# Two-layer transformer block: multi-head latent attention followed by gated linear attention

A Trainium2 kernel in Tile, and a series of changes to it. Each change is traced through the code, then its result is given.

The first layer projects 2304 tokens into latent queries, keys and values held in DRAM, then runs attention over 40 `steps`, each one head pair and one query chunk. The generator `maxima` computes score maxima on TensorE and VectorE ahead of use, `close` reduces them and writes the negated maximum into a row of `qs`, and `scores` adds that row before the exponential on ScalarE. The exponentials go into a nine-slot `ring`; `scores` and `burst` sum them, and `burst` multiplies them with the values into `po` and later has `finish` normalise the result. Tile orders accesses by data dependencies and by slot release, while instructions wrapped in `pe_op` also go through `tc.keep_in_program_order` once `pinned` is True. The second layer runs gated linear attention with chunked states and writes the output rows.

## The kernel

This version passes the check below. Parts that the changes do not touch are left out, as marked.

~~~python
import math
from contextlib import ExitStack
import numpy as np
import concourse.bass as bass
import concourse.tile as tile
from concourse import mybir
from concourse._compat import with_exitstack
F32 = mybir.dt.float32
F32R = mybir.dt.float32r
BF16 = mybir.dt.bfloat16
AF = mybir.ActivationFunctionType
ALU = mybir.AluOpType
AX = mybir.AxisListType
PSUM = bass.MemoryType.PSUM
DRAM = bass.MemoryType.DRAM
P = 128
D = 1024
CTX = 256
SEQ = 2048
T = CTX + SEQ
KT = D // P
NT = T // P
EPS = 1e-6
QR, KVR = 384, 256
HEADS = 16
NPAIR = HEADS // 2
CHUNKS = [(0, CTX)] + [(CTX + 512 * i, 512) for i in range(SEQ // 512)]
MLA_COLS = QR + KVR + 64 + D
SCALE = 96 ** -0.5
class K:
    def __init__(self, tc):
        self.tc = tc
        self.nc = tc.nc
    def hi(self, eng, out, in_):
        nc = self.nc
        if eng == "a":
            return nc.scalar.copy(out, in_)
        if eng == "p":
            return nc.gpsimd.tensor_scalar(out, in_, 1.0, 1.0, op0=ALU.mult, op1=ALU.mult)
        return nc.vector.tensor_copy(out, in_)
    def lo(self, eng, out, in_, h):
        e = self.nc.gpsimd if eng == "p" else self.nc.vector
        return e.tensor_tensor(out, in_, h.bitcast(F32), op=ALU.subtract)
    def mm3(self, ps, terms):
        nc = self.nc
        n = len(terms)
        for i, (ah, al, bh, bl) in enumerate(terms):
            nc.tensor.matmul(ps, ah, bh, start=(i == 0), stop=False)
            nc.tensor.matmul(ps, ah, bl, start=False, stop=False)
            nc.tensor.matmul(ps, al, bh, start=False, stop=(i == n - 1))
def modulation_block(k, layer, nb, w, wp, ps, pt, gT, shT, ng, I, sel, condT, gates, gbc_d, bufs, tag="mod_s", bias=None):
# ... lines 52 to 57 left out
    if bias is None:
        bias = wp.tile([2, 512], F32, name="mod_b", tag="mod_b", bufs=bufs)
        nc.sync.dma_start(bias, I["ada_b"][layer:layer + 1, cs].to_broadcast([2, 512]))
    m = wp.tile([P, 512], F32, name="mod_s", tag=tag, bufs=bufs)
# ... lines 62 to 78 left out
    else:
        for j in range(gates):
            pt = bank()
            nc.tensor.matmul(pt, sel[:, j * P:j * P + P], m, start=True, stop=True)
            gs = wp.tile([P, 512], F32, name="mod_g", tag="mod_g", bufs=1)
            nc.scalar.copy(gs, pt)
            nc.sync.dma_start(gbc_d[j, :, (nb - 4) * 512:(nb - 4) * 512 + 512], gs)
def modulation_load(k, layer, nb, wp, dst=None):
    ws = []
    for hf in range(2):
        w = wp.tile([P, 4, 512], F32, name="mod_w", tag="mod_w") if dst is None else dst[:, 4 * hf:4 * hf + 4]
        k.nc.sync.dma_start(w, k.I["ada_w"][layer, hf * 512:hf * 512 + 512, nb * 512:nb * 512 + 512].rearrange("(k p) n -> p k n", p=P))
        ws += [w[:, kk, :] for kk in range(4)]
    return ws
def rstd_col(k, pool, ss, n, mhalf):
    nc = k.nc
    v = pool.tile([P, 1], F32, name="rs_v", tag="rs_v")
    nc.vector.tensor_scalar(v, ss, 1.0 / n, EPS, op0=ALU.mult, op1=ALU.add)
    r = pool.tile([P, 1], F32, name="rs_r", tag="rs_r")
    nc.gpsimd.tensor_tensor(r, v, mhalf, op=ALU.pow)
    return r
def body(ctx, tc, I, out, stop=99, dbg=None):
# ... lines 101 to 103 left out
    def pool(name, bufs=2, side="left", space=None):
        kw = dict(name=name, bufs=bufs, side=side, reuse_waits="tile")
        if space is not None:
            kw["space"] = space
        return tc.tile_pool(**kw)
    dram = ctx.enter_context(tc.tile_pool(name="dram", bufs=1, space=DRAM))
    keep = ctx.enter_context(pool("keep", 1))
    ident = keep.tile([P, P], F32, name="ident")
    nc.sync.dma_start(ident, I["ident"])
    ones = keep.tile([P, P], F32, name="ones")
    nc.vector.memset(ones, 1.0)
    onesr = keep.tile([P, 2 * T // P], F32R, name="onesr")
    nc.vector.tensor_copy(onesr, ones[:, 0:2 * T // P])
    mhalf = keep.tile([P, 1], F32, name="mhalf")
    nc.vector.memset(mhalf, -0.5)
    epsc = keep.tile([P, 1], F32, name="epsc")
    nc.vector.memset(epsc, EPS)
    gT = [keep.tile([P, KT, 2], F32, name=f"gT{i}") for i in range(2)]
    shT = [keep.tile([P, KT, 2], F32, name=f"shT{i}") for i in range(2)]
    ng = [keep.tile([P, KT], F32, name=f"ng{i}") for i in range(2)]
    conds = ExitStack()
    cnd = conds.enter_context(pool("cond", 1))
    sel = cnd.tile([P, 2 * P], F32, name="sel")
    nc.sync.dma_start(sel, I["sel"])
    condT = cnd.tile([P, KT, 32], F32, name="condT")
    nc.vector.memset(condT, 0.0)
    gbc_d = [dram.tile([2, P, D], F32, name=f"gbc{i}_d") for i in range(2)]
    gate_d = dram.tile([KT, P, T], F32, name="gate_d")
    cqn_d = [dram.tile([P, 5, n], F32, name=f"cqn{c0}_d") for c0, n in CHUNKS]
    kr_d = [dram.tile([32, T], F32, name=f"kr{s}_d") for s in "hl"]
    k_d = [dram.tile([NPAIR, P, n], F32, name=f"k{c0}_d") for c0, n in CHUNKS]
    qn_d = [dram.tile([NPAIR, P, n], F32, name=f"qn{c0}_d") for c0, n in CHUNKS]
    qr_d = [dram.tile([NPAIR, 2, 32, n], F32, name=f"qr{c0}_d") for c0, n in CHUNKS]
    v_d = dram.tile([T, D], F32, name="v_d")
    y0_d = dram.tile([P, 2, 512], F32, name="y0_d")
    o_d = [dram.tile([NPAIR, P, n], F32, name=f"o{c0}_d") for c0, n in CHUNKS]
    xn_d = dram.tile([T, D], F32, name="xn_d")
    h_d = [[dram.tile([P, KT, 256], F32, name=f"h{s}{i}_d") for i in range(T // 256)] for s in "hl"]
    gq_d = dram.tile([4, P, SEQ], F32, name="gq_d")
    gk_d = dram.tile([4, P, T], F32, name="gk_d")
    gg_d = [dram.tile([4, P, T], F32, name=f"gg{s}_d") for s in "fb"]
    gv_d = dram.tile([T, 4, 256], F32, name="gv_d")
    gg8_d = dram.tile([SEQ, 4, 256], F32, name="gg8_d")
    on_d = dram.tile([SEQ, 4, 256], F32, name="on_d")
    pend = []
    def defer(f, n=3):
        pend.append([n, f])
    def tick(n=1):
        for p_ in pend:
            p_[0] -= n
        while pend and pend[0][0] <= 0:
            pend.pop(0)[1]()
    def store(dst, src, n=1):
        defer(lambda: nc.scalar.dma_start(dst, src), n)
    LAT = QR + KVR + 64
    w1a = ExitStack()
    wap = w1a.enter_context(pool("w1a", 1, "right"))
    wa_ = [wap.tile([P, KT, LAT], F32R, name=f"wa{s}", tag=f"wa{s}") for s in "hl"]
# ... lines 162 to 164 left out
    def w_in(dst, c0, n, ws, kt):
        nc.sync.dma_start(ws[:, :n], I["mla_w_in"][kt * P:kt * P + P, c0:c0 + n])
        def parts():
            k.hi("a" if c0 == 0 else "p", dst[0][:, kt, :], ws[:, :n])
            k.lo("p" if c0 == 0 and kt % 2 else "v", dst[1][:, kt, :], ws[:, :n], dst[0][:, kt, :])
        return parts
    with pool("p1", 2) as sp, pool("ps1", 2, space=PSUM) as psp:
        crow = sp.tile([16, P], F32, name="crow", tag="tab", bufs=1)
        nc.sync.dma_start(crow[0:8], I["c"][0].rearrange("(k p) -> k p", p=P))
        nc.sync.dma_start(crow[8:16], I["c_ctx"].rearrange("(k p) -> k p", p=P))
        nrow = sp.tile([16, P], F32, name="nrow", tag="rb", bufs=1)
        nc.sync.dma_start(nrow, I["norm_g"].rearrange("l (k p) -> (l k) p", p=P))
        pt = psp.tile([P, 512], F32, name="ptr", tag="ptr")
# ... lines 178 to 183 left out
        mb = [sp.tile([2, D], F32, name="mb", tag="xt", bufs=4) for _ in range(2)]
# ... lines 185 to 187 left out
        for i, s in enumerate("hl"):
            t = wpool.tile([P, 2, KT, 512], F32, name=f"mw{i}", tag=f"wb{s}")
# ... lines 190 to 193 left out
        parts = [w_in(wa_, 0, LAT, sp.tile([P, D], F32, name="ws", tag="h2", bufs=10), kt) for kt in range(KT)]
        blocks = []
        for nb in order:
            pm = [psp.tile([P, 512], F32, name="pj", bufs=4) for _ in range(2)]
# ... lines 198 to 206 left out
        wb_ = [wpool.tile([P, KT, D], F32R, name=f"wb{s}", tag=f"wb{s}") for s in "hl"]
        gn = wpool.tile([P, 5], F32, name="gn")
        nc.sync.dma_start(gn[:, 0:3], I["mla_q_norm"].rearrange("(k p) -> p k", p=P))
        nc.sync.dma_start(gn[:, 3:5], I["mla_kv_norm"].rearrange("(k p) -> p k", p=P))
        def kv_weights():
            wu = [wap.tile([P, 4 * D + 2 * CTX], F32R, name=f"wu{s}", tag=f"wa{s}") for s in "hl"]
            w2 = [t[:, 0:4 * D].rearrange("p (f c) -> p f c", f=2) for t in wu]
            for hf in (1, 0):
                for f in range(2):
                    ws = wst.tile([P, D], F32, name="ws", tag="ws")
# ... lines 217 to 220 left out
            ws = wst.tile([P, D], F32, name="ws", tag="ws")
# ... lines 222 to 227 left out
        for ci, (c0, n) in enumerate(CHUNKS):
# ... lines 229 to 233 left out
            if ci == 0:
                for kt in range(KT):
                    w_in(wb_, LAT, D, wst.tile([P, D], F32, name="ws", tag="ws"), kt)()
            tab = sp.tile([64, 512], F32, name="tab", bufs=1)
            nc.sync.dma_start(tab[:, :n], I["tabk"][:, c0:c0 + n])
            raw = sp.tile([P, 5, 512], F32, name="raw", bufs=1)
            sq = sp.tile([P, 2, 512], F32, name="sq", bufs=1)
            for (w0, m, what) in groups:
# ... lines 242 to 246 left out
                ps = psp.tile([P, 512], F32, name="pj", bufs=4)
# ... lines 248 to 251 left out
                if what == "kr":
                    t1 = sp.tile([32, 512], F32, name="kt1", tag="s2")
                    t2 = sp.tile([32, 512], F32, name="kt2", tag="s2")
# ... lines 255 to 257 left out
                    kh = sp.tile([32, 512], F32R, name="kh", tag="g")
                    kl = sp.tile([32, 512], F32R, name="kl", tag="g")
# ... lines 260 to 263 left out
                elif isinstance(what, int):
# ... lines 265 to 268 left out
                    else:
                        s2 = sp.tile([P, 512], F32, name="s2", tag="s2")
                        nc.scalar.activation(s2[:, :n], ps[:, :n], AF.Square)
                        nc.gpsimd.tensor_tensor(sq[:, j, :n], sq[:, j, :n], s2[:, :n], op=ALU.add)
                    if what == 4:
                        for j, fs in ((0, range(3)), (1, range(3, 5))):
                            pss = psp.tile([P, 512], F32, name="pss", bufs=1)
                            nc.tensor.matmul(pss[:, :n], ones, sq[:, j, :n], start=True, stop=True)
                            rb = sp.tile([P, 512], F32, name="rb", tag="rb", bufs=1)
# ... lines 278 to 282 left out
                else:
                    g = sp.tile([P, 512], F32, name="g", tag="g")
# ... lines 285 to 295 left out
    wqh = wqp.tile([P, 3, D + 512], F32R, name="wqh")
    wql = wqp.tile([P, 3, D + 512], F32R, name="wql")
    cq3 = {}
    def load_c3(ci):
        n = CHUNKS[ci][1]
        cq = wqp.tile([P, 3, 512], F32, name="cq3", bufs=1)
        nc.sync.dma_start(cq[:, :, :n], cqn_d[ci][:, 0:3, :])
        return cq
    def q_weights(f, sp):
        for u in range(2):
            ws = sp.tile([P, 768], F32, name="ws3")
            cs = slice(768 * u, 768 * u + 768)
            nc.sync.dma_start(ws, I["mla_w_uq"][f * P:f * P + P, cs])
            k.hi("p", wqh[:, f, cs], ws)
            k.lo("v", wql[:, f, cs], ws, wqh[:, f, cs])
    with pool("p2c", 2, "right") as cp, pool("p2", 2) as sp, pool("ps2", 6, space=PSUM) as psp:
        def load_c(ci):
            c0, n = CHUNKS[ci]
            cq = cp.tile([P, 2, 512], F32, name="cq")
            nc.sync.dma_start(cq[:, :, :n], cqn_d[ci][:, 3:5, :])
            return cq
        def latent(ci):
            n = CHUNKS[ci][1]
            cq = cqs.pop(ci)
            ch = cp.tile([P, 2, 512], F32R, name="ch")
            cl = cp.tile([P, 2, 512], F32R, name="cl")
            for f in range(2):
                k.hi("p", ch[:, f, :n], cq[:, f, :n])
                k.lo("v", cl[:, f, :n], cq[:, f, :n], ch[:, f, :n])
            if ci + 2 < len(CHUNKS):
                cqs[ci + 2] = load_c(ci + 2)
            lat[ci] = (ch, cl)
        cqs = {ci: load_c(ci) for ci in range(1, 3)}
        lat = {0: c_first}
        for ci, (c0, n) in enumerate(CHUNKS):
# ... lines 331 to 335 left out
            for t in range(n // P):
                ts = slice(t * P, t * P + P)
                vs = sp.tile([P, D], F32, name="vs", bufs=3)
                for g in range(2):
                    ps = psp.tile([P, 512], F32, name="pj")
# ... lines 341 to 345 left out
            for pr in range(NPAIR):
                if pr == 2 and ci + 1 < len(CHUNKS):
                    latent(ci + 1)
                ps = psp.tile([P, 512], F32, name="pj")
                ws = slice(pr * P, pr * P + P)
                k.mm3(ps[:, :n], [(wuh[:, f, ws], wul[:, f, ws], ch[:, f, :n], cl[:, f, :n]) for f in range(2)])
                kk = sp.tile([P, 512], F32, name="kk", bufs=6)
# ... lines 353 to 362 left out
    kbs = [kvp.tile([P, 8 * D], F32R, name="kbs0"), kvp.tile([P, 4 * T], F32R, name="kbs1")]
    kb = [[kbs[b][:, s * T:s * T + T] for s in range(2)] for b in range(2)]
    kr = [kbs[1][:, s * T:s * T + T] for s in (2, 3)]
    def key_rows():
        for j in range(2):
            for i, r0, s in ((0, 0, 0), (0, 32, 1), (1, 0, 0)):
                tc.keep_in_program_order(nc.sync.dma_start(kr[i][64 * j + r0:64 * j + r0 + 32, :].bitcast(F32), kr_d[s]))
            tc.keep_in_program_order(nc.sync.dma_start(kr[1][64 * j + 32:64 * j + 33, :].bitcast(F32), onesr[:, 0:T // P].bitcast(F32)))
    steps = [(pr, ci) for pr in range(NPAIR) for ci in range(len(CHUNKS))]
    vts, qss, live = {}, {}, {}
    def load_k(pr, ci):
        c0, n = CHUNKS[ci]
        kf = qsp.tile([P, 2, 512], F32, name="kf", tag="qf", bufs=2)
        nc.sync.dma_start(kf[:, 0, :n], k_d[ci][pr])
        def put():
            dst = [kb[pr % 2][s][:, c0:c0 + n] for s in range(2)]
            i_ = k.hi("p", dst[0], kf[:, 0, :n])
            if pr == 0 and ci < 2:
                tc.keep_in_program_order(i_)
            k.lo("p", dst[1], kf[:, 0, :n], dst[0])
        return put
    def load_q(si):
        pr, ci = steps[si]
        c0, n = CHUNKS[ci]
        qf = qsp.tile([P, 2, 512], F32, name="qf", tag="qf", bufs=2)
# ... lines 388 to 391 left out
        def put():
            qs = qsp.tile([P, 2, 2, n], F32R, name="qs", tag=f"qs{n}", bufs=3 if n == 512 else 1)
            k.hi("p", qs[:, 0, :, :n], qf[:, :, :n])
            k.lo("p", qs[:, 1, :, :n], qf[:, :, :n], qs[:, 0, :, :n])
            qss[si] = qs
        return put
    tasks, puts = [], []
    def fetch(limit=2):
        if puts and (len(puts) == limit or not tasks):
            puts.pop(0)()
        if tasks:
            f, a = tasks.pop(0)
            puts.append(f(*a))
    closes, closed = [], set()
    def maxima():
        for si, (pr, ci) in enumerate(steps):
            n = CHUNKS[ci][1]
            nq = n // P
            keys = CTX if ci == 0 else T
            qs = qss[si]
            mx = qsp.tile([P, 8, 5], F32, name="mx", bufs=4)
            kh = kb[pr % 2][0]
            npart = -(-keys // 512)
            for t in range(nq):
                for b in range(npart):
                    w = min(512, keys - b * 512)
                    bs = slice(b * 512, b * 512 + w)
                    ps = [pmp.tile([P, 512], F32, name="pmx") for _ in range(2)]
                    for i, kk in enumerate((kh, kr[0])):
                        for j in range(2):
                            js = slice(64 * j, 64 * j + 64)
                            pe_op(nc.tensor.matmul(ps[j][:, :w], qs[js, 0, i, t * P:t * P + P], kk[js, bs], start=(i == 0), stop=(i == 1)))
                    for j in range(2):
                        pe_op(nc.vector.reduce_max(mx[:, j * nq + t, b:b + 1], ps[j][:, :w], axis=AX.X))
                    if (t, b) == (nq - 1, npart - 1):
                        closes.append(close(si, qs, mx, nq, npart))
                    yield
    def close(si, qs, mx, nq, npart):
        n = nq * P
        mc = qsp.tile([P, 8], F32, name="mc", bufs=3)
        pe_op(nc.vector.reduce_max(mc[:, :2 * nq], mx[:, :2 * nq, :npart], axis=AX.X))
        yield
        pt = pmp.tile([P, 512], F32, name="pmx")
        pe_op(nc.tensor.transpose(pt[:2 * nq, :P], mc[:, :2 * nq], ident))
        yield
        closed.add(si)
        mr = qsp.tile([8, P], F32R, name="mr", bufs=3)
        pe_op(nc.vector.tensor_scalar(mr[:2 * nq, :], pt[:2 * nq, :P], -1.0, None, op0=ALU.mult))
        for j in range(2):
            (nc.scalar if pinned else nc.sync).dma_start(qs[64 * j + 32:64 * j + 33, 1, 1, :n].bitcast(F32), mr[j * nq:j * nq + nq, :].bitcast(F32))
    pinned = False
    def pe_op(i_):
        return tc.keep_in_program_order(i_) if pinned else i_
    stream = maxima()
    fed, lead, due = 0, 30, 0.0
    with pool("p2q", 2) as sp, pool("ps2q", 5, space=PSUM) as psp:
        wuh, wul = wqh, wql
        for n_, shp, dt, bufs in (("kk", [P, 512], F32, 4), ("t1", [P, 512], F32, 4), ("t2", [P, 512], F32, 2), ("tabq", [P, 2, 512], F32, 1),
                                  ("ch3", [P, 3, 512], F32R, 2), ("cl3", [P, 3, 512], F32R, 2)):
            sp.tile(shp, dt, name=n_, bufs=bufs)
        def latent(ci):
            n = CHUNKS[ci][1]
            cq = cq3.pop(ci) if ci in cq3 else load_c3(ci)
            ch = sp.tile([P, 3, 512], F32R, name="ch3")
            cl = sp.tile([P, 3, 512], F32R, name="cl3")
            for f in range(3):
                i_ = k.hi("p", ch[:, f, :n], cq[:, f, :n])
                if ci == 0:
                    tc.keep_in_program_order(i_)
                k.lo("v", cl[:, f, :n], cq[:, f, :n], ch[:, f, :n])
            lat[ci] = (ch, cl)
        lat = {}
        latent(0)
        def feed():
            nonlocal fed, due
            due += 0.96
            while fed < min(due, lead):
                fed += 1
                next(stream, None)
                while closes:
                    for _ in closes.pop():
                        pass
        for ci, (c0, n) in enumerate(CHUNKS):
            ch, cl = lat.pop(ci)
            if ci == 1:
                key_rows()
                tasks += [(load_k, (0, c)) for c in range(len(CHUNKS))] + [(load_q, (0,)), (load_q, (1,))]
            if ci == 3:
                tasks.append((load_q, (2,)))
            if ci == 4:
                tc.keep_in_program_order(nc.scalar.preload_act_table_set("natural_log_exp_and_others"))
            for pr in range(NPAIR):
                if pr == 1 and ci + 1 < len(CHUNKS):
                    latent(ci + 1)
                if (ci == 1 and pr % 2 == 0) or (ci == 2 and pr < 5) or (ci == 3 and pr in (2, 4)):
                    fetch()
                ps = psp.tile([P, 512], F32, name="pj")
                ws = slice(pr * P, pr * P + P)
                k.mm3(ps[:, :n], [(wuh[:, f, ws], wul[:, f, ws], ch[:, f, :n], cl[:, f, :n]) for f in range(3)])
                kk = sp.tile([P, 512], F32, name="kk", bufs=4)
                k.hi("a", kk[:, :n], ps[:, :n])
                tick()
                store(qn_d[ci][pr], kk[:, :n])
                if ci >= 3:
                    feed()
            tab = sp.tile([P, 2, 512], F32, name="tabq", bufs=1)
            nc.sync.dma_start(tab[:, :, :n], I["tab"][:, :, c0:c0 + n])
            for g in range(2):
                pab = []
                for r in range(2):
                    ps = psp.tile([P, 512], F32, name="pj")
# ... lines 503 to 505 left out
                for r in range(2):
                    t1 = sp.tile([P, 512], F32, name="t1", bufs=4)
                    t2 = sp.tile([P, 512], F32, name="t2")
                    nc.vector.tensor_tensor(t1[:, :n], pab[r][:, :n], tab[:, 0, :n], op=ALU.mult)
                    nc.vector.tensor_tensor(t2[:, :n], pab[1 - r][:, :n], tab[:, 1, :n], op=ALU.mult)
                    nc.gpsimd.tensor_tensor(t1[:, :n], t1[:, :n], t2[:, :n], op=(ALU.subtract if r == 0 else ALU.add))
                    tick()
                    store(qr_d[ci][4 * g:4 * g + 4, :, 16 * r:16 * r + 16, :].rearrange("q h d t -> (q h) d t"), t1[:, :n])
                    if ci >= 3:
# ... lines 515 to 518 left out
    if stop <= 2:
        dbg(locals())
        return
    assert len(qss) == 3 and not tasks and not puts
    wo = {}
    with pool("p3", 2) as sp, pool("ps3", 2, space=PSUM) as psp:
        def load_v(pr):
            vt = sp.tile([P, NT, P], F32, name="vt")
            nc.sync.dma_start(vt, v_d[:, pr * P:pr * P + P].rearrange("(t p) c -> p t c", p=P))
            vts[pr] = vt
        RING = 9
        ring = sp.tile([P, RING, 2, 512], F32, name="pe", bufs=1)
        def scores(si, kt, nk):
            pr, ci = steps[si]
            n = CHUNKS[ci][1]
            kh, kl = kb[pr % 2]
            qs = qss[si]
            if kt == 0:
                assert si in closed
                gt = sp.tile([P, 512], F32, name="gt")
                nc.sync.dma_start(gt[:, :n], gate_d[pr, :, CHUNKS[ci][0]:CHUNKS[ci][0] + n])
                live[si] = dict(gt=gt, acc=sp.tile([P, 2, 512], F32, name="acc"), wait=[], open=False)
            st = psp.tile([P, 2, 512], F32, name="st", bufs=2)
            ks = slice(kt * P, kt * P + P)
            terms = [(kh, 0, 0, 64), (kh, 1, 0, 64), (kl, 0, 0, 64), (kr[0], 0, 1, 64), (kr[1], 1, 1, 33)]
            for i, (a, s, r, m) in enumerate(terms):
                for j in range(2):
                    js = slice(64 * j, 64 * j + m)
                    pe_op(nc.tensor.matmul(st[:, j, :n], a[js, ks], qs[js, s, r, :n], start=(i == 0), stop=(i == len(terms) - 1)))
            pe = ring[:, slot(si, kt)]
            nc.scalar.activation(pe[:, :, :n], st[:, :, :n], AF.Exp, scale=SCALE)
            if nk == 2 or kt % 6 > 2:
                add(si, pe)
        def slot(si, kt):
            pr, ci = steps[si]
            return (75 * pr + (3 + 18 * (ci - 1) if ci else 0) + kt) % RING
        def add(si, part):
            n = CHUNKS[steps[si][1]][1]
            st_ = live[si]
            acc = st_["acc"]
            if steps[si][1] == 0:
                st_["wait"].append(part)
                if len(st_["wait"]) == 2:
                    a, b = st_["wait"]
                    nc.gpsimd.tensor_tensor(acc[:, :, :n], a[:, :, :n], b[:, :, :n], op=ALU.add)
            elif not st_["open"]:
                st_["wait"].append(part)
            else:
                nc.gpsimd.tensor_tensor(acc, acc, part, op=ALU.add)
        def thirds(si, kt):
            st_ = live[si]
            part = sp.tile([P, 2, 512], F32, name="part", bufs=1) if kt else st_["acc"]
            s0 = slot(si, kt)
            for j in range(2):
                for c in (0, 256):
                    src = ring[:, s0:s0 + 3, j, c:c + 256].rearrange("p s c -> p c s")
                    pe_op(nc.vector.tensor_reduce(part[:, j, c:c + 256], src, axis=AX.X, op=ALU.add))
            if kt:
                add(si, part)
            else:
                st_["open"] = True
                for pe in st_["wait"]:
                    add(si, pe)
        def values(si, kt, nk):
            pr, ci = steps[si]
            n = CHUNKS[ci][1]
            st_ = live[si]
            if kt == 0:
                st_["po"] = psp.tile([P, 512], F32, name="po", bufs=1)
            po, pe, vt = st_["po"], ring[:, slot(si, kt)], vts[pr]
            for j in range(2):
                pe_op(nc.tensor.matmul(po[64 * j:64 * j + 64, :n], vt[:, kt, 64 * j:64 * j + 64], pe[:, j, :n], start=(kt == 0), stop=(kt == nk - 1)))
        def gated(si):
            n = CHUNKS[steps[si][1]][1]
            st_ = live[si]
            st_["ob"] = sp.tile([P, 512], F32, name="ob")
            pe_op(nc.vector.tensor_tensor(st_["ob"][:, :n], st_["po"][:, :n], st_["gt"][:, :n], op=ALU.mult))
        def finish(si):
            pr, ci = steps[si]
            n = CHUNKS[ci][1]
            st_ = live.pop(si)
            acc, ob = st_["acc"], st_["ob"]
            pss = pmp.tile([P, 512], F32, name="pmx")
            for j in range(2):
                pe_op(nc.tensor.matmul(pss[64 * j:64 * j + 64, :n], ones[:, 0:64], acc[:, j, :n], start=True, stop=True))
            rs = sp.tile([P, 512], F32, name="rs", bufs=1)
            nc.scalar.activation(rs[:, :n], pss[:, :n], AF.Ln)
            nc.scalar.activation(rs[:, :n], rs[:, :n], AF.Exp, scale=-1.0)
            nc.gpsimd.tensor_tensor(ob[:, :n], ob[:, :n], rs[:, :n], op=ALU.mult)
            (nc.scalar if si == len(steps) - 1 else nc.sync).dma_start(o_d[ci][pr, :, :], ob[:, :n])
        def mods():
            for layer, nb in [(0, 4), (0, 5)] + [(1, nb) for nb in range(6)]:
                w = modulation_load(k, layer, nb, sp)
                yield
                bank = lambda: pmp.tile([P, 512], F32, name="pmx")
                for i, _ in enumerate(modulation_block(k, layer, nb, w, sp, bank(), bank, gT[layer], shT[layer], ng[layer], I, sel, condT, 2 - layer, gbc_d[layer], 1)):
                    if i:
                        yield
                yield
        def first_o():
            of = sp.tile([P, KT, P], F32, name="of0", tag="vt")
            nc.sync.dma_start(of, o_d[0][:, :, 0:P].rearrange("k p t -> p k t"))
            oh, ol = [qsp.tile([P, KT, P], F32R, name=f"o0{s}", tag="qf", bufs=2) for s in "hl"]
            tc.keep_in_program_order(k.hi("a", oh, of))
            tc.keep_in_program_order(k.lo("v", ol, of, oh))
            return oh, ol
        def first_y(oh, ol):
            ps = [pmp.tile([P, 512], F32, name="pmx") for _ in range(2)]
            for kt in range(KT):
                for u in range(2):
                    us = slice(u * 512, u * 512 + 512)
                    for i, (a, b) in enumerate(((oh, 0), (oh, 1), (ol, 0))):
                        nc.tensor.matmul(ps[u], a[:, kt, :], wo[kt][b][:, us], start=(kt == i == 0), stop=(kt == KT - 1 and i == 2))
            y0 = ring[:, 0]
            for u in range(2):
                nc.scalar.copy(y0[:, u, :], ps[u])
            nc.scalar.dma_start(y0_d, y0)
        def out_load(b):
            raw = []
            for u in range(2):
                ws = sp.tile([P, 2, D], F32, name="wso", tag="mod_w")
                r0 = 512 * b + 256 * u
                nc.sync.dma_start(ws, I["mla_w_out"][r0:r0 + 256, :].rearrange("(k p) n -> p k n", p=P))
                raw += [ws[:, 0, :], ws[:, 1, :]]
            return raw
        def out_weights(b, raw):
            w = kvp.tile([P, 8 * D], F32R, name=f"wo{b}", tag=f"kbs{b}")
            w2 = [w[:, 4 * D * s:4 * D * s + 4 * D].rearrange("p (k n) -> p k n", k=4) for s in range(2)]
            for kt in range(4):
                tc.keep_in_program_order(k.hi("a", w2[0][:, kt, :], raw[kt]))
                tc.keep_in_program_order(k.lo("p", w2[1][:, kt, :], raw[kt], w2[0][:, kt, :]))
                wo[4 * b + kt] = (w2[0][:, kt, :], w2[1][:, kt, :])
        items = [(si, kt, (CTX if ci == 0 else T) // P) for si, (pr, ci) in enumerate(steps) for kt in range((CTX if ci == 0 else T) // P)]
        load_v(0)
        rate = (sum(20 if ci else 2 for _, ci in steps) - fed) / (len(items) - 24)
        fed0 = fed
        pinned = True
        done, extra, nv, nb = [], mods(), 0, 0
        bursts = {i + (4 if nk == 2 else 1): i + 1 for i, (si, kt, nk) in enumerate(items) if kt % 6 == 5 or kt == nk - 1}
        def burst(i):
            nonlocal nv, nb, fed
            group = items[nv:bursts[i]]
            nv = bursts[i]
            nb += 1
            if fed < fed0 + rate * i:
                fed += 1
                next(stream, None)
            cl = list(closes)
            closes.clear()
            for c in cl:
                next(c)
            for si, kt, nk in group:
                if nk > 2 and kt % 6 == 0:
                    thirds(si, kt)
            for si, kt, nk in group:
                values(si, kt, nk)
            while done:
                finish(done.pop(0))
            si, kt, nk = group[-1]
            if kt == nk - 1:
                gated(si)
                done.append(si)
            for c in cl:
                next(c)
            for c in cl:
                next(c, None)
            if nb > 4 and nb % 3 == 0 and i < len(items) - 70:
                next(extra, None)
        for i, (si, kt, nk) in enumerate(items):
            if steps[si][1] == 1 and kt == 6 and steps[si][0] + 1 < NPAIR:
                tasks += [(load_k, (steps[si][0] + 1, c)) for c in range(len(CHUNKS))]
                load_v(steps[si][0] + 1)
            if kt == 0 and steps[si][1]:
# ... lines 692 to 696 left out
            if fed < fed0 + rate * (i + 1):
                fed += 1
                next(stream, None)
            scores(si, kt, nk)
            if i == len(items) - 70:
# ... lines 702 to 704 left out
            if i == len(items) - 40:
                raw = out_load(1)
            if i == len(items) - 30:
                o0 = first_o()
            if i in bursts:
                burst(i)
        assert nv == len(items) - 6 and max(bursts) == len(items)
        burst(len(items))
        out_weights(1, raw)
        for si in done:
            finish(si)
# ... lines 716 to 726 left out
    w4 = [wg.tile([P, 4096], F32R, name=f"w4{i}") for i in range(4)]
# ... lines 728 to 730 left out
    def prep(h, sp, g, wbufs=2):
        cs = slice(96 + h * 768 + 384 * g, 480 + h * 768 + 384 * g)
        for kt in range(KT):
            ws = sp.tile([P, 512], F32, name="wsg", tag="wsg", bufs=wbufs)
# ... lines 735 to 741 left out
    masks = wg.tile([P, 7, 64], mybir.dt.uint8, name="masks")
    reset = wg.tile([P, 512], BF16, name="reset")
    gbias = wg.tile([P, 2, 4], F32, name="gbias")
    def prep_all(sp):
# ... lines 746 to 748 left out
        ws = sp.tile([P, 512], F32, name="wsg", tag="wsg", bufs=4)
# ... lines 750 to 754 left out
        for q in range(2):
            ws = sp.tile([P, 512], F32, name="wsg", tag="wsg", bufs=4)
# ... lines 757 to 761 left out
        for d in range(2):
            ws = sp.tile([P, 512], F32, name="wsg", tag="wsg", bufs=4)
            wt = sp.tile([P, 512], F32R, name="wsh", tag="wsg", bufs=4)
# ... lines 765 to 769 left out
    with pool("p4", 2) as sp, pool("ps4", 2, space=PSUM) as psp:
        pre = prep_all(sp)
        hf = sp.tile([P, KT, P], F32, name="hf4", bufs=1)
        gb0 = sp.tile([P, D], F32, name="gb0", bufs=1)
        for n_ in ("ss", "rs_v", "rs_r"):
            sp.tile([P, 1], F32, name=n_, tag=n_)
        sp.tile([P, D], BF16, name="junk", tag="junk", bufs=1)
        sp.tile([P, 512], F32, name="wsg", tag="wsg", bufs=4)
        def finish_rows(t, ps, xt):
            yt = sp.tile([P, D], F32, name="yt", tag="yt")
# ... lines 780 to 787 left out
        def to_hT(t, xh):
            cond = 1 if t < 2 else 0
            for u in range(2):
                pt = psp.tile([P, 512], F32, name="ptr4", tag="ptr4")
# ... lines 792 to 796 left out
            h2 = sp.tile([P, 2, KT, P], F32R, name="h24", tag="h24", bufs=1)
# ... lines 798 to 801 left out
        def load_o(t):
            of = sp.tile([P, KT, P], F32, name="of", tag="of")
            oc, ot = (0, t * P) if t < 2 else (1 + (t - 2) // 4, (t - 2) % 4 * P)
            nc.sync.dma_start(of, o_d[oc][:, :, ot:ot + P].rearrange("k p t -> p k t"))
            return of
# ... lines 807 to 809 left out
        def split_o(t):
            of = ofs.pop(t)
            oh, ol = parts[t] = [sp.tile([P, KT, P], F32R, name=f"o{s}", tag=f"o{s}{t % 2}", bufs=1) for s in "hl"]
            k.hi("p" if t == 1 else "a", oh, of)
            k.lo("p" if t == 1 else "v", ol, of, oh)
            if t + 2 < NT:
                ofs[t + 2] = load_o(t + 2)
        split_o(1)
        for t in range(NT):
# ... lines 819 to 821 left out
            xt = sp.tile([P, D], F32, name="xt4", tag="xt4")
            nc.sync.dma_start(xt, I["ctx"][0, ts, :] if t < 2 else I["x"][0, t * P - CTX:t * P - CTX + P, :])
            ps = []
            if t == 0:
                y0 = sp.tile([P, 2, 512], F32, name="y0", tag="yt")
# ... lines 827 to 832 left out
            for u in range(2 if t else 0):
                us = slice(u * 512, u * 512 + 512)
                p_ = psp.tile([P, 512], F32, name="py", bufs=3)
# ... lines 836 to 851 left out
    LOG = 1.0 / 16.0
    late = ExitStack()
    ltp = late.enter_context(pool("late", 1))
    rT = ltp.tile([P, T], F32R, name="rT", tag="rT")
    gpr = ExitStack()
    gp = gpr.enter_context(pool("gp", 2))
    gp.tile([P, 512], F32, name="wsg", tag="wsg", bufs=2)
# ... lines 859 to 868 left out
    def load_h(ci):
        c0 = 256 * ci
        pair = []
        for s in range(2):
            ht = gp.tile([P, KT, 256], F32R, name=f"ht{s}", tag=f"ht{s}{loads[0] % 2}", bufs=1)
# ... lines 874 to 877 left out
    def ranks(ci, hk):
        c0 = 256 * ci
        ps = pjp.tile([P, 512], F32, name="pp")
        yield from terms(ps[:96, :256], [(wr[0][:, kt, :], wr[1][:, kt, :], hk[kt][0], hk[kt][1]) for kt in range(KT)])
        rh = gp.tile([96, 512], F32R, name="rh", tag="e5", bufs=5)
# ... lines 883 to 886 left out
    def keys(h, ci, hk, g):
        c0 = 256 * ci
        ps = pjp.tile([P, 512], F32, name="pp")
        yield from terms(ps[:, :256], [(win[g][0][:, kt, 0:P], win[g][1][:, kt, 0:P], hk[kt][0], hk[kt][1]) for kt in range(KT)])
        e = gp.tile([P, 512], F32, name="qke", tag="e5", bufs=5)
# ... lines 892 to 897 left out
    def decays(h, c0, n):
        for d in range(2):
            ps = pjp.tile([P, 512], F32, name="pp")
            nc.tensor.matmul(ps[:, :n], gw[:, d, h * P:h * P + P], rT[0:96, c0:c0 + n], start=True, stop=True)
            e = gp.tile([P, 512], F32, name="ge", tag="e5", bufs=5)
            m = gp.tile([P, 512], F32, name="gm", tag="e5", bufs=5)
# ... lines 904 to 912 left out
    def rows(h, ci, hk, g):
        ps = pjp.tile([P, 512], F32, name="pp")
# ... lines 915 to 917 left out
        e = gp.tile([P, 512], F32, name="vge", tag="e5", bufs=5)
# ... lines 919 to 922 left out
    ORDER = list(range(1, NC2)) + [0]
    seq = list(range(NC2)) + 3 * ORDER + ORDER[:-1]
    hks = []
    def next_h():
        while len(hks) < 2 and seq:
            hks.append(load_h(seq.pop(0)))
        return hks.pop(0)
# ... lines 930 to 961 left out
    def view(t, off, dims):
        a = t[:, 0, 0:1]
        return bass.AP(tensor=a.tensor, offset=a.offset + off, ap=[list(a.ap[0])] + [list(d) for d in dims])
    def block(h, blk, dirs, need_q):
        c0 = 0 if blk < 0 else CTX + blk * 512
        w = CTX if blk < 0 else 512
        qk = sp.tile([P, 2, 512], F32, name="qk", tag="qk")
        b = sp.tile([P, 2, 512], F32, name="b", tag="b")
        v = sp.tile([P, 4, 256], F32, name="v", tag="v")
        tot = sp.tile([P, 2, 4], F32, name="tot", tag="tot")
# ... lines 972 to 982 left out
    def khat(d, qk, b, nch):
        w = nch * P
        e = sp.tile([P, 512], F32, name="ke", tag="ke", bufs=1)
# ... lines 986 to 991 left out
    def khat_rows(e, nch):
        w = nch * P
        pt = psp.tile([P, 512], F32, name="pk", tag="pk")
        for i in range(nch):
            nc.tensor.transpose(pt[:, i * P:i * P + P], e[:, i * P:i * P + P], ident)
        kt_ = sp.tile([P, 512], F32, name="kt_", tag="kt_", bufs=1)
        nc.scalar.copy(kt_[:, :w], pt[:, :w])
        return kt_
    def updates(kh, v, chunks):
        out_ = {}
        for i, c in enumerate(chunks):
            if i % 2 == 0:
                ps = psp.tile([P, 2, 256], F32, name="pk", tag="pk")
            nc.tensor.matmul(ps[:, i % 2, :], kh[:, c * P:c * P + P], v[:, c, :], start=True, stop=True)
            out_[c] = ps[:, i % 2, :]
        return out_
    def advance(add, tot_c, s_in, s_out):
        if s_in is None:
            nc.vector.tensor_copy(s_out, add)
        else:
            nc.vector.scalar_tensor_tensor(s_out, s_in, tot_c, add, op0=ALU.mult, op1=ALU.add)
    def core(h, after=None):
        s_b = sp.tile([P, 16, 256], F32, name="s_b", tag="s_b", bufs=1)
        sc = sp.tile([P, 256], F32, name="sc", tag="sc", bufs=1)
        order = (-1, 3, 2, 1, 0)
        def stage1(blk):
            qk, b, v, tot, nch = block(h, blk, (1,), False)
            return khat(1, qk, b, nch), v, tot, nch
# ... lines 1020 to 1036 left out
        def factors(c, li):
            hl = 64 >> li
            nn = 512 // (2 * hl)
            ex = sp.tile([P, 2, 512], F32, name="ex", tag="ex", bufs=3)
# ... lines 1041 to 1046 left out
            df = sp.tile([P, 2, 512], F32, name="df", tag="df", bufs=1)
# ... lines 1048 to 1053 left out
        def half(t, u, cross):
            b = 64 * (1 - u if cross else u)
            return t.rearrange("p (c t) -> p c t", t=P)[64 * u:64 * u + 64, :, b:b + 64]
        def quarters(qq, kk, cross):
            pg = psp.tile([P, 512], F32, name="pg", tag="pg")
            for i in range(4):
                for u in range(2):
                    a, b = i * P + 64 * u, i * P + 64 * (1 - u if cross else u)
                    nc.tensor.matmul(pg[64 * u:64 * u + 64, 64 * i:64 * i + 64], kk[:, a:a + 64], qq[:, b:b + 64], start=True, stop=True)
            return pg
        def four(t, ps=slice(None)):
            return t[ps, 0:256].rearrange("p (c t) -> p c t", t=64)
        def pairs(c, li, ex):
            pg = quarters(*ex, li == 0)
            if li == 0:
                nc.scalar.copy(half(c["at"], 0, True), four(pg, slice(0, 64)))
                nc.vector.tensor_copy(half(c["at"], 1, True), four(pg, slice(64, 128)))
            else:
                nc.vector.copy_predicated(four(c["ad"]), masks[:, li, :].unsqueeze(1).to_broadcast([P, 4, 64]), four(pg))
        def placed(c):
            for u in range(2):
                nc.scalar.copy(half(c["at"], u, False), four(c["ad"], slice(64 * u, 64 * u + 64)))
        def begin(blk):
            while q_at[0] < 16 * h + 2 * blk + 2 + (h == 3):
                next(proj, None)
            qk, b, v, tot, _ = block(h, blk, (0, 1), True)
            return dict(qk=qk, b=b, v=v, tot=tot, blk=blk)
        def middle(c):
            qe = sp.tile([P, 2, 512], F32, name="qe", tag="qe")
# ... lines 1083 to 1086 left out
            c["at"] = sp.tile([P, 512], F32, name="at", tag="at", bufs=1)
            c["ad"] = sp.tile([P, 256], F32, name="ad", tag="ad", bufs=1)
            pg = quarters(c["qk"][:, 0, :], c["qk"][:, 1, :], False)
            nc.scalar.activation(c["ad"], pg[:, 0:256], AF.Copy, scale=2.0)
        def gate(c):
            gt = sp.tile([P, 4, 256], F32, name="gt8", tag="gt8", bufs=1)
            nc.sync.dma_start(gt, gg8_d[c["blk"] * 512:c["blk"] * 512 + 512, h, :].rearrange("(c p) d -> p c d", p=P))
            c["gt"] = gt
        def gate2(c):
            sg = sp.tile([P, 4, 256], F32, name="sg", tag="df", bufs=1)
            nc.scalar.activation(sg, c["gt"], AF.Exp, scale=-1.0)
            nc.scalar.activation(sg, sg, AF.Ln, bias=1.0)
            nc.scalar.activation(sg, sg, AF.Exp, scale=-1.0)
            nc.vector.tensor_tensor(c["gt"], c["gt"], sg, op=ALU.mult)
# ... lines 1101 to 1107 left out
        for i in range(2):
            s2 = sp.tile([P, 256], F32, name="sf", tag="sf", bufs=5)
# ... lines 1110 to 1115 left out
        for blk in range(4):
# ... lines 1117 to 1136 left out
            for i in range(4):
                if i in add:
                    s2 = sp.tile([P, 256], F32, name="sf", tag="sf", bufs=5)
# ... lines 1140 to 1143 left out
            sq = sp.tile([P, 4], F32, name="oss", tag="oss", bufs=1)
            osb = sp.tile([P, 4, 256], F32, name="osb", tag="osb", bufs=1)
            for i2 in range(2):
                po = psp.tile([P, 2, 256], F32, name="po", tag="po", bufs=1)
# ... lines 1148 to 1155 left out
                for i1 in range(2):
                    i = 2 * i2 + i1
                    junk = sp.tile([P, 256], BF16, name="ojunk", tag="ojunk", bufs=1)
                    nc.scalar.activation(junk, osb[:, i, :], AF.Square, accum_out=sq[:, i:i + 1])
                yield 1.5
            rr = sp.tile([P, 4], F32, name="orr", tag="orr", bufs=1)
# ... lines 1162 to 1174 left out
    NCORE, NFILL, LEAD = 148, 215, 20
# ... lines 1176 to 1187 left out
    def out_rows(t):
        rs_ = slice(t * P, t * P + P)
        on = fp.tile([P, D], F32, name="on")
        nc.sync.dma_start(on, on_d[rs_].rearrange("p h d -> p (h d)"))
        xt = fp.tile([P, D], F32, name="xt6", bufs=3)
        nc.sync.dma_start(xt, xn_d[CTX + t * P:CTX + t * P + P, :])
        oh = fp.tile([P, KT, P], F32R, name="oh6")
        ol = fp.tile([P, KT, P], F32R, name="ol6")
        for u in range(2):
            pt = fps.tile([P, 512], F32, name="ptr6", bufs=1)
# ... lines 1198 to 1205 left out
        for u in range(2):
            us = slice(u * 512, u * 512 + 512)
            ps = fps.tile([P, 512], F32, name="py6")
            yield from terms(ps, [(oh[:, kt, :], ol[:, kt, :], w2[kt][0][:, us], w2[kt][1][:, us]) for kt in range(KT)])
            nc.vector.tensor_tensor(xt[:, us], ps, xt[:, us], op=ALU.add)
        ss = fp.tile([P, 1], F32, name="ss", tag="ss")
        junk = fp.tile([P, D], BF16, name="junk", tag="junk", bufs=1)
# ... lines 1213 to 1233 left out
    def after(blk):
        ready[0] = blk + 1
    fin = ltp.tile([P, 2 * D + 2], F32, name="fin", tag="rT")
# ... lines 1237 to 1240 left out
    def out_w(b, wp, tag, w):
        t2 = [w4[2 * (1 - b) + s].rearrange("p (k n) -> p k n", k=4) for s in range(2)]
        for kt in range(4):
            for c0 in range(0, D, w):
                ws = wp.tile([P, w], F32, name="ws6", tag=tag)
# ... lines 1246 to 1287 left out
def normed_rows(k, sp, src, r0, n, mhalf):
    nc = k.nc
    xs = []
    for t in range(n // P):
        xt = sp.tile([P, D], F32, name="xt", tag="xt", bufs=4)
        nc.sync.dma_start(xt, src[0, r0 + t * P:r0 + t * P + P, :])
        norm_rows(k, sp, xt, mhalf)
        xs.append(xt)
    return xs
def norm_rows(k, sp, xt, mhalf, dst=None):
    nc = k.nc
    ss = sp.tile([P, 1], F32, name="ss", tag="ss")
    junk = sp.tile([P, D], BF16, name="junk", tag="junk", bufs=1)
    nc.scalar.activation(junk, xt, AF.Square, accum_out=ss)
    r = rstd_col(k, sp, ss, D, mhalf)
    nc.gpsimd.tensor_scalar(xt if dst is None else dst, xt, r, 1.0, op0=ALU.mult, op1=ALU.mult)
def transposed(k, sp, psp, xs, n, gT, shT, cond, ident):
    nc = k.nc
    for kt in range(KT):
        pt = psp.tile([P, 512], F32, name="ptr", tag="ptr")
        for t in range(n // P):
            nc.tensor.transpose(pt[:, t * P:t * P + P], xs[t][:, kt * P:kt * P + P], ident)
        hf = sp.tile([P, 512], F32, name="hf", tag="hf")
        nc.vector.tensor_scalar(hf[:, :n], pt[:, :n], gT[:, kt, cond:cond + 1], shT[:, kt, cond:cond + 1], op0=ALU.mult, op1=ALU.add)
        h2 = sp.tile([P, 2, 512], F32R, name="h2", tag="h2", bufs=10)
# ... lines 1313 to 1315 left out
def kernel(**inputs):
# ... lines 1317 to 1320 left out
    aps = {n: nc.dram_tensor(f"in_{n}", v.shape, mybir.dt.from_np(v.dtype), kind="ExternalInput").ap() for n, v in arrays.items()}
    out = nc.dram_tensor("out", (1, SEQ, D), F32, kind="ExternalOutput").ap()
# ... lines 1323 to 1327 left out
def layout(inputs):
# ... lines 1329 to 1350 left out
    a["tab"] = np.stack([np.tile(cos, (8, 1)), np.tile(sin, (8, 1))], axis=1).astype(f)
# ... lines 1352 to 1370 left out
~~~

## The check

Each version is built for the chip and then run in the instruction-level simulator with its race detector on. The run must end, and the outputs must be finite and agree with the reference within bounds. A version can fail by a data race (a PSUM bank conflict among them), a semaphore race, a deadlock, NaN or inf, wrong values, a read of memory that it has not written, or a refusal by the build. The simulator fills memory that was never written with NaN and refuses most reads of bytes that still belong to an earlier tile. Tile gives a tile its slot at its first write; tiles of one tag take their slots in the order in which the code first writes them, while other ready work may be reordered; a deadlock over slots is found when the kernel is built.

## Change 1, to the kernel above

~~~diff
--- before.py
+++ after.py
@@ -435,10 +435,10 @@
         pe_op(nc.tensor.transpose(pt[:2 * nq, :P], mc[:, :2 * nq], ident))
         yield
         closed.add(si)
-        mr = qsp.tile([8, P], F32R, name="mr", bufs=3)
-        pe_op(nc.vector.tensor_scalar(mr[:2 * nq, :], pt[:2 * nq, :P], -1.0, None, op0=ALU.mult))
+        mr = qsp.tile([8, P], F32R, name="mr", bufs=2)
+        nc.vector.tensor_scalar(mr[:2 * nq, :], pt[:2 * nq, :P], -1.0, None, op0=ALU.mult)
         for j in range(2):
-            (nc.scalar if pinned else nc.sync).dma_start(qs[64 * j + 32:64 * j + 33, 1, 1, :n].bitcast(F32), mr[j * nq:j * nq + nq, :].bitcast(F32))
+            nc.sync.dma_start(qs[64 * j + 32:64 * j + 33, 1, 1, :n].bitcast(F32), mr[j * nq:j * nq + nq, :].bitcast(F32))
     pinned = False
     def pe_op(i_):
         return tc.keep_in_program_order(i_) if pinned else i_
@@ -464,7 +464,7 @@
         latent(0)
         def feed():
             nonlocal fed, due
-            due += 0.96
+            due += 0.82
             while fed < min(due, lead):
                 fed += 1
                 next(stream, None)
~~~

The change gives `mr` two buffers instead of three, leaves its `tensor_scalar` in `close` unpinned, always sends its rows through `nc.sync`, and lowers the pace of `feed` from 0.96 to 0.82. Two things are to be checked: whether every step is in `closed` before `scores` asserts it, and whether each `mr` and `pmx` slot is released without a circular wait against pinned instructions.

`feed` runs 16 times in each of chunks 3 and 4: once per `pr`, and twice in each of four `r` passes, as a later diff's context prints. `due` ends at 26.24 and `fed` at 27. Steps 0 and 1 cost 2 + 20 yields, so both are closed by then. `rate` is (656 - 27) / 568. Before copying `closes`, each burst brings `fed` to at least `fed0 + rate * i`, then runs all three `next` calls. Item 14 makes yield 42, burst 14 closes step 2, item 20 asserts it. The last step needs 656 by burst 568, where the line equals 656; item 574 asserts it.

`mr` is written by the unpinned `tensor_scalar` and read by unpinned `nc.sync` DMAs, which need that write and earlier `put` writes. In `pmx`, `pt` is read by this `tensor_scalar`, `pss` by an unpinned `Ln`, and each `maxima` pair by the `reduce_max` calls written behind its matmuls; the change leaves the `pmx` tiles of `mods` and `first_y` alone.

Those calls need `mx`: at most two ended steps await a burst and one is open, three tiles for four slots. No wait points forward.

Verdict: it passes the check.

Result: the version passed the check.

## Change 2, on top of change 1

~~~diff
--- before.py
+++ after.py
@@ -409,7 +409,7 @@
             nq = n // P
             keys = CTX if ci == 0 else T
             qs = qss[si]
-            mx = qsp.tile([P, 8, 5], F32, name="mx", bufs=4)
+            mx = qsp.tile([P, 8, 5], F32, name="mx", bufs=2)
             kh = kb[pr % 2][0]
             npart = -(-keys // 512)
             for t in range(nq):
@@ -422,14 +422,14 @@
                             js = slice(64 * j, 64 * j + 64)
                             pe_op(nc.tensor.matmul(ps[j][:, :w], qs[js, 0, i, t * P:t * P + P], kk[js, bs], start=(i == 0), stop=(i == 1)))
                     for j in range(2):
-                        pe_op(nc.vector.reduce_max(mx[:, j * nq + t, b:b + 1], ps[j][:, :w], axis=AX.X))
+                        nc.vector.reduce_max(mx[:, j * nq + t, b:b + 1], ps[j][:, :w], axis=AX.X)
                     if (t, b) == (nq - 1, npart - 1):
                         closes.append(close(si, qs, mx, nq, npart))
                     yield
     def close(si, qs, mx, nq, npart):
         n = nq * P
-        mc = qsp.tile([P, 8], F32, name="mc", bufs=3)
-        pe_op(nc.vector.reduce_max(mc[:, :2 * nq], mx[:, :2 * nq, :npart], axis=AX.X))
+        mc = qsp.tile([P, 8], F32, name="mc", bufs=2)
+        nc.vector.reduce_max(mc[:, :2 * nq], mx[:, :2 * nq, :npart], axis=AX.X)
         yield
         pt = pmp.tile([P, 512], F32, name="pmx")
         pe_op(nc.tensor.transpose(pt[:2 * nq, :P], mc[:, :2 * nq], ident))
@@ -478,8 +478,6 @@
                 tasks += [(load_k, (0, c)) for c in range(len(CHUNKS))] + [(load_q, (0,)), (load_q, (1,))]
             if ci == 3:
                 tasks.append((load_q, (2,)))
-            if ci == 4:
-                tc.keep_in_program_order(nc.scalar.preload_act_table_set("natural_log_exp_and_others"))
             for pr in range(NPAIR):
                 if pr == 1 and ci + 1 < len(CHUNKS):
                     latent(ci + 1)
@@ -492,7 +490,7 @@
                 k.hi("a", kk[:, :n], ps[:, :n])
                 tick()
                 store(qn_d[ci][pr], kk[:, :n])
-                if ci >= 3:
+                if ci >= 3 or (ci == 2 and pr >= 4):
                     feed()
             tab = sp.tile([P, 2, 512], F32, name="tabq", bufs=1)
             nc.sync.dma_start(tab[:, :, :n], I["tab"][:, :, c0:c0 + n])
@@ -511,7 +509,7 @@
                     nc.gpsimd.tensor_tensor(t1[:, :n], t1[:, :n], t2[:, :n], op=(ALU.subtract if r == 0 else ALU.add))
                     tick()
                     store(qr_d[ci][4 * g:4 * g + 4, :, 16 * r:16 * r + 16, :].rearrange("q h d t -> (q h) d t"), t1[:, :n])
-                    if ci >= 3:
+                    if ci >= 2:
                         feed()
                         feed()
         tick(9)
@@ -521,6 +519,7 @@
         return
     assert len(qss) == 3 and not tasks and not puts
     wo = {}
+    tc.keep_in_program_order(nc.scalar.preload_act_table_set("natural_log_exp_and_others"))
     with pool("p3", 2) as sp, pool("ps3", 2, space=PSUM) as psp:
         def load_v(pr):
             vt = sp.tile([P, NT, P], F32, name="vt")
@@ -592,7 +591,7 @@
             n = CHUNKS[steps[si][1]][1]
             st_ = live[si]
             st_["ob"] = sp.tile([P, 512], F32, name="ob")
-            pe_op(nc.vector.tensor_tensor(st_["ob"][:, :n], st_["po"][:, :n], st_["gt"][:, :n], op=ALU.mult))
+            nc.vector.tensor_tensor(st_["ob"][:, :n], st_["po"][:, :n], st_["gt"][:, :n], op=ALU.mult)
         def finish(si):
             pr, ci = steps[si]
             n = CHUNKS[ci][1]
@@ -619,8 +618,8 @@
             of = sp.tile([P, KT, P], F32, name="of0", tag="vt")
             nc.sync.dma_start(of, o_d[0][:, :, 0:P].rearrange("k p t -> p k t"))
             oh, ol = [qsp.tile([P, KT, P], F32R, name=f"o0{s}", tag="qf", bufs=2) for s in "hl"]
-            tc.keep_in_program_order(k.hi("a", oh, of))
-            tc.keep_in_program_order(k.lo("v", ol, of, oh))
+            k.hi("a", oh, of)
+            k.lo("v", ol, of, oh)
             return oh, ol
         def first_y(oh, ol):
             ps = [pmp.tile([P, 512], F32, name="pmx") for _ in range(2)]
@@ -645,8 +644,8 @@
             w = kvp.tile([P, 8 * D], F32R, name=f"wo{b}", tag=f"kbs{b}")
             w2 = [w[:, 4 * D * s:4 * D * s + 4 * D].rearrange("p (k n) -> p k n", k=4) for s in range(2)]
             for kt in range(4):
-                tc.keep_in_program_order(k.hi("a", w2[0][:, kt, :], raw[kt]))
-                tc.keep_in_program_order(k.lo("p", w2[1][:, kt, :], raw[kt], w2[0][:, kt, :]))
+                k.hi("a", w2[0][:, kt, :], raw[kt])
+                k.lo("p" if kt == 2 else "v", w2[1][:, kt, :], raw[kt], w2[0][:, kt, :])
                 wo[4 * b + kt] = (w2[0][:, kt, :], w2[1][:, kt, :])
         items = [(si, kt, (CTX if ci == 0 else T) // P) for si, (pr, ci) in enumerate(steps) for kt in range((CTX if ci == 0 else T) // P)]
         load_v(0)
@@ -654,11 +653,10 @@
         fed0 = fed
         pinned = True
         done, extra, nv, nb = [], mods(), 0, 0
-        bursts = {i + (4 if nk == 2 else 1): i + 1 for i, (si, kt, nk) in enumerate(items) if kt % 6 == 5 or kt == nk - 1}
-        def burst(i):
+        def burst(i, end=False):
             nonlocal nv, nb, fed
-            group = items[nv:bursts[i]]
-            nv = bursts[i]
+            group = items[nv:i]
+            nv = i
             nb += 1
             if fed < fed0 + rate * i:
                 fed += 1
@@ -706,9 +704,8 @@
                 raw = out_load(1)
             if i == len(items) - 30:
                 o0 = first_o()
-            if i in bursts:
+            if i and (items[i - 1][1] % 6 == 5 or items[i - 1][1] == items[i - 1][2] - 1):
                 burst(i)
-        assert nv == len(items) - 6 and max(bursts) == len(items)
         burst(len(items))
         out_weights(1, raw)
         for si in done:
~~~

The change halves `mx`, trims `mc`, unpins several operations, moves the activation-table preload, starts `feed` during the third chunk, and runs each burst one item after its group ends. Two things are to be checked: whether `qss` and `kb` hold what `maxima` reads when the earlier `feed` calls reach it, and whether two `mx` slots suffice when `stream` enters further steps before `close` runs.

`fetch` runs four times in chunk 1 and at `pr` 0 to 4 of chunk 2. Calls 3 to 7 run the five key `put`s, calls 8 and 9 those of queries 0 and 1; the ninth stands at `pr` 4, ahead of that pass's first `feed()`. `key_rows()` stands in chunk 1. Step 2 is entered at yield 23, which takes 27 calls at 0.82: 12 in chunk 2 and 15 in chunk 3. Query 2's `put` runs at `pr` 4 of chunk 3, before the fifth call there.

`fed` stops at 30 and `rate` is 626 / 568. Yields 82, 84 and 85 fall in items 47, 49 and 50, so step 6 asks for an `mx` before burst 50 writes the closes of steps 4 and 5. Three tiles meet two slots, but neither `reduce_max` is pinned. The one in `close` needs step 4's complete `mx` and an `mc` slot, and the transposes that free `mc` are pinned in bursts 14 and 32. It can run ahead, freeing step 4's slot; step 6's `pmx` pair then drains and the pinned matmuls proceed.

Verdict: it passes the check.

Result: the version passed the check.

## Change 3, on top of change 2

~~~diff
--- before.py
+++ after.py
@@ -402,7 +402,7 @@
         if tasks:
             f, a = tasks.pop(0)
             puts.append(f(*a))
-    closes, closed = [], set()
+    closes = []
     def maxima():
         for si, (pr, ci) in enumerate(steps):
             n = CHUNKS[ci][1]
@@ -422,21 +422,20 @@
                             js = slice(64 * j, 64 * j + 64)
                             pe_op(nc.tensor.matmul(ps[j][:, :w], qs[js, 0, i, t * P:t * P + P], kk[js, bs], start=(i == 0), stop=(i == 1)))
                     for j in range(2):
-                        nc.vector.reduce_max(mx[:, j * nq + t, b:b + 1], ps[j][:, :w], axis=AX.X)
+                        pe_op(nc.vector.reduce_max(mx[:, j * nq + t, b:b + 1], ps[j][:, :w], axis=AX.X))
                     if (t, b) == (nq - 1, npart - 1):
                         closes.append(close(si, qs, mx, nq, npart))
                     yield
     def close(si, qs, mx, nq, npart):
         n = nq * P
         mc = qsp.tile([P, 8], F32, name="mc", bufs=2)
-        nc.vector.reduce_max(mc[:, :2 * nq], mx[:, :2 * nq, :npart], axis=AX.X)
+        pe_op(nc.vector.reduce_max(mc[:, :2 * nq], mx[:, :2 * nq, :npart], axis=AX.X))
         yield
         pt = pmp.tile([P, 512], F32, name="pmx")
         pe_op(nc.tensor.transpose(pt[:2 * nq, :P], mc[:, :2 * nq], ident))
         yield
-        closed.add(si)
         mr = qsp.tile([8, P], F32R, name="mr", bufs=2)
-        nc.vector.tensor_scalar(mr[:2 * nq, :], pt[:2 * nq, :P], -1.0, None, op0=ALU.mult)
+        pe_op(nc.vector.tensor_scalar(mr[:2 * nq, :], pt[:2 * nq, :P], -1.0, None, op0=ALU.mult))
         for j in range(2):
             nc.sync.dma_start(qs[64 * j + 32:64 * j + 33, 1, 1, :n].bitcast(F32), mr[j * nq:j * nq + nq, :].bitcast(F32))
     pinned = False
@@ -533,10 +532,9 @@
             kh, kl = kb[pr % 2]
             qs = qss[si]
             if kt == 0:
-                assert si in closed
                 gt = sp.tile([P, 512], F32, name="gt")
                 nc.sync.dma_start(gt[:, :n], gate_d[pr, :, CHUNKS[ci][0]:CHUNKS[ci][0] + n])
-                live[si] = dict(gt=gt, acc=sp.tile([P, 2, 512], F32, name="acc"), wait=[], open=False)
+                live[si] = dict(gt=gt, acc=sp.tile([P, 2, 512], F32, name="acc"), seen=[])
             st = psp.tile([P, 2, 512], F32, name="st", bufs=2)
             ks = slice(kt * P, kt * P + P)
             terms = [(kh, 0, 0, 64), (kh, 1, 0, 64), (kl, 0, 0, 64), (kr[0], 0, 1, 64), (kr[1], 1, 1, 33)]
@@ -554,30 +552,18 @@
         def add(si, part):
             n = CHUNKS[steps[si][1]][1]
             st_ = live[si]
-            acc = st_["acc"]
-            if steps[si][1] == 0:
-                st_["wait"].append(part)
-                if len(st_["wait"]) == 2:
-                    a, b = st_["wait"]
-                    nc.gpsimd.tensor_tensor(acc[:, :, :n], a[:, :, :n], b[:, :, :n], op=ALU.add)
-            elif not st_["open"]:
-                st_["wait"].append(part)
-            else:
-                nc.gpsimd.tensor_tensor(acc, acc, part, op=ALU.add)
+            st_["seen"].append(part)
+            if len(st_["seen"]) > 1:
+                a = st_["seen"][0] if len(st_["seen"]) == 2 else st_["acc"]
+                nc.gpsimd.tensor_tensor(st_["acc"][:, :, :n], a[:, :, :n], part[:, :, :n], op=ALU.add)
         def thirds(si, kt):
-            st_ = live[si]
-            part = sp.tile([P, 2, 512], F32, name="part", bufs=1) if kt else st_["acc"]
+            part = sp.tile([P, 2, 512], F32, name="part", bufs=1)
             s0 = slot(si, kt)
             for j in range(2):
                 for c in (0, 256):
                     src = ring[:, s0:s0 + 3, j, c:c + 256].rearrange("p s c -> p c s")
                     pe_op(nc.vector.tensor_reduce(part[:, j, c:c + 256], src, axis=AX.X, op=ALU.add))
-            if kt:
-                add(si, part)
-            else:
-                st_["open"] = True
-                for pe in st_["wait"]:
-                    add(si, pe)
+            add(si, part)
         def values(si, kt, nk):
             pr, ci = steps[si]
             n = CHUNKS[ci][1]
@@ -591,7 +577,7 @@
             n = CHUNKS[steps[si][1]][1]
             st_ = live[si]
             st_["ob"] = sp.tile([P, 512], F32, name="ob")
-            nc.vector.tensor_tensor(st_["ob"][:, :n], st_["po"][:, :n], st_["gt"][:, :n], op=ALU.mult)
+            pe_op(nc.vector.tensor_tensor(st_["ob"][:, :n], st_["po"][:, :n], st_["gt"][:, :n], op=ALU.mult))
         def finish(si):
             pr, ci = steps[si]
             n = CHUNKS[ci][1]
@@ -654,34 +640,31 @@
         pinned = True
         done, extra, nv, nb = [], mods(), 0, 0
         def burst(i, end=False):
-            nonlocal nv, nb, fed
+            nonlocal nv, nb
             group = items[nv:i]
             nv = i
             nb += 1
-            if fed < fed0 + rate * i:
-                fed += 1
-                next(stream, None)
             cl = list(closes)
             closes.clear()
             for c in cl:
                 next(c)
             for si, kt, nk in group:
-                if nk > 2 and kt % 6 == 0:
-                    thirds(si, kt)
-            for si, kt, nk in group:
                 values(si, kt, nk)
             while done:
                 finish(done.pop(0))
+            if nb > 4 and nb % 3 == 0 and i < len(items) - 70:
+                next(extra, None)
+            for c in cl:
+                next(c)
+            for si, kt, nk in group:
+                if nk > 2 and kt % 6 == 0:
+                    thirds(si, kt)
             si, kt, nk = group[-1]
             if kt == nk - 1:
                 gated(si)
                 done.append(si)
             for c in cl:
-                next(c)
-            for c in cl:
                 next(c, None)
-            if nb > 4 and nb % 3 == 0 and i < len(items) - 70:
-                next(extra, None)
         for i, (si, kt, nk) in enumerate(items):
             if steps[si][1] == 1 and kt == 6 and steps[si][0] + 1 < NPAIR:
                 tasks += [(load_k, (steps[si][0] + 1, c)) for c in range(len(CHUNKS))]
@@ -692,7 +675,7 @@
                     tasks.insert(sum(f is load_q for f, _ in tasks), (load_q, (s,)))
             if i % 3 == 1:
                 fetch(1)
-            if fed < fed0 + rate * (i + 1):
+            while fed < fed0 + rate * (i + 1):
                 fed += 1
                 next(stream, None)
             scores(si, kt, nk)
~~~

The change pins the `maxima` and `close` vector operations and the `gated` multiply, drops `closed` and its assertion, simplifies the sums into `acc`, and reorders `burst`. Two things are to be checked: whether each `close` reduction precedes, in the pinned order, the `mx` write that needs its slot, and whether `close` issues its write into `qs` before `scores` reads that row.

`feed` is called 12 + 16 + 16 times at 0.82, so `lead` caps `fed` at 30, and `rate` is 626 / 568. Step 4 ends at yield 82, the 2-yield step 5 at 84, and yield 85 opens step 6. With `while`, item 46 reaches 82, item 47 reaches 83, and item 48, whose target is 84.0035, draws both 84 and 85. The bursts around this are `burst(44)` and `burst(50)`, so the closes of steps 4 and 5 are written after step 6's first `mx` write.

`mx` has two slots, held by steps 4 and 5. Step 6's `reduce_max` waits for step 4's slot. That slot is released only after the `reduce_max` into `mc` in `close`, and `pe_op` now pins both on VectorE, with the close behind the waiting write. Neither can issue. The unread `pmx` pair keeps its slots, so the pinned matmuls stop too.

The `qs` order is sound: step 2 ends in item 9, `burst(14)` writes its DMAs, and item 20 reads the row. The circle over `mx` remains.

Verdict: it deadlocks.

Result: the version deadlocked.

~~~text
DeadlockException: Deadlock detected!
Tile vt_7269 (needed by I-7270, InstDMACopy from kernel.py::525) is waiting for a slot of tag 'vt' (without tag= or offset=, a tile's tag is its name) of pool 'p3' (bufs=2); all of that tag's slots are held by vt_5067, vt_5262.
Tile mod_w_7314 (needed by I-7315, InstDMACopy from kernel.py::90) is waiting for a slot of tag 'mod_w' (without tag= or offset=, a tile's tag is its name) of pool 'p3' (bufs=2); all of that tag's slots are held by mod_w_5947, mod_w_5949.
Tile mod_b_7815 (needed by I-7816, InstDMACopy from kernel.py::60) is waiting for a slot of tag 'mod_b' (without tag= or offset=, a tile's tag is its name) of pool 'p3' (bufs=1); all of that tag's slots are held by mod_b_6442.
[cut]
~~~

## Change 4, to the kernel above

~~~diff
--- before.py
+++ after.py
@@ -365,7 +365,7 @@
     kr = [kbs[1][:, s * T:s * T + T] for s in (2, 3)]
     def key_rows():
         for j in range(2):
-            for i, r0, s in ((0, 0, 0), (0, 32, 1), (1, 0, 0)):
+            for i, r0, s in ((0, 0, 0), (0, 32, 0), (1, 0, 1)):
                 tc.keep_in_program_order(nc.sync.dma_start(kr[i][64 * j + r0:64 * j + r0 + 32, :].bitcast(F32), kr_d[s]))
             tc.keep_in_program_order(nc.sync.dma_start(kr[1][64 * j + 32:64 * j + 33, :].bitcast(F32), onesr[:, 0:T // P].bitcast(F32)))
     steps = [(pr, ci) for pr in range(NPAIR) for ci in range(len(CHUNKS))]
@@ -392,7 +392,11 @@
         def put():
             qs = qsp.tile([P, 2, 2, n], F32R, name="qs", tag=f"qs{n}", bufs=3 if n == 512 else 1)
             k.hi("p", qs[:, 0, :, :n], qf[:, :, :n])
-            k.lo("p", qs[:, 1, :, :n], qf[:, :, :n], qs[:, 0, :, :n])
+            k.lo("p", qs[:, 1, 0, :n], qf[:, 0, :n], qs[:, 0, 0, :n])
+            k.hi("p", qs[:, 1, 1, :n], qs[:, 0, 1, :n].bitcast(F32))
+            for j in range(2):
+                rs_ = slice(64 * j + 32, 64 * j + 64)
+                k.lo("p", qs[rs_, 0, 1, :n], qf[rs_, 1, :n], qs[rs_, 1, 1, :n])
             qss[si] = qs
         return put
     tasks, puts = [], []
@@ -417,10 +421,15 @@
                     w = min(512, keys - b * 512)
                     bs = slice(b * 512, b * 512 + w)
                     ps = [pmp.tile([P, 512], F32, name="pmx") for _ in range(2)]
-                    for i, kk in enumerate((kh, kr[0])):
+                    for j in range(2):
+                        js = slice(64 * j, 64 * j + 64)
+                        pe_op(nc.tensor.matmul(ps[j][:, :w], qs[js, 0, 0, t * P:t * P + P], kh[js, bs], start=True, stop=False))
+                    for u in range(2):
                         for j in range(2):
-                            js = slice(64 * j, 64 * j + 64)
-                            pe_op(nc.tensor.matmul(ps[j][:, :w], qs[js, 0, i, t * P:t * P + P], kk[js, bs], start=(i == 0), stop=(i == 1)))
+                            js = slice(64 * j + 32 * u, 64 * j + 32 * u + 32)
+                            us = slice(u * w // 2, (u + 1) * w // 2)
+                            ks = slice(b * 512 + us.start, b * 512 + us.stop)
+                            pe_op(nc.tensor.matmul(ps[j][:, us], qs[js, 1, 1, t * P:t * P + P], kr[0][js, ks], start=False, stop=True))
                     for j in range(2):
                         pe_op(nc.vector.reduce_max(mx[:, j * nq + t, b:b + 1], ps[j][:, :w], axis=AX.X))
                     if (t, b) == (nq - 1, npart - 1):
~~~

The change rearranges the high and low rope parts in `qs` and `kr`, and splits the rope matmul in `maxima` into two 32-row matmuls over column halves. Two things are to be checked: whether matmuls from different row tiles into one `ps` bank are kept apart in time, and whether `scores` still sums the same three rope products plus the `mr` row.

For each `j` the new loop writes `ps[j]` with one 64-row matmul, then with two 32-row matmuls. For `j` = 0 these take operands from partitions 0 to 31 and from 32 to 63, which are different row tiles of one tiling mode. Both write all 128 partitions of `ps[0]`; a `[P, 512]` F32 tile is 2048 bytes per partition, one bank. In step 0, `w` is 256, so the columns are 0 to 127 and 128 to 255.

The Trainium skill's PSUM page says that row tiles may not write one bank and quadrant together, that software must order them, and that 4 or more columns raise an error. Disjoint columns do not help. Between the two stands only the `j` = 1 matmul on another bank, and nothing makes the second wait for the first. The TensorE page says matmuls in distinct row groups run concurrently, so queue order does not separate them. The chip reports this collision as an error too.

`scores` keeps its sum: `kr[0]` pairs key high with query high and low, and `kr[1]` pairs key low with query high, plus the `mr` row. The bank collision remains.

Verdict: it fails with a data race.

Result: the version failed with a data race.

~~~text
PsumBankConflict: PSUM bank conflict (core 0): PE WRITE(pmx_4457) and the earlier PE WRITE(pmx_4457) both use PSUM bank 5, partitions 0-31, and nothing orders them: the earlier instruction is PE instruction #2676 and engine PE is only synchronized with PE instructions through #2628. PSUM collision: two Tensor Engine matmuls from different row tiles (stationary operands at SBUF partitions 0 and 32, tiling mode 32x128) write the same PSUM bank quadrant (partitions 0-127 and 0-127) without ordering. The PE array runs different row tiles of one tiling mode concurrently; on trn2 this is NRT error 1004 (PSUM_COLLISION) at 4 or more fp32 columns per matmul and silently wrong sums at 1-2 columns. Order the two with a semaphore wait, or put them on different banks. (neuron-cc's scheduler fences such pairs, in a pass concourse does not run; Tile serializes the accesses to each PSUM bank.)
[cut]
~~~
